# Two-layer hybrid transformer step with MLA, GQA, pooling and gated FFN

A Trainium2 kernel in Tile, and a series of changes to it. Each change is traced through the code, then its result is given.

Each of two layers normalises 640 tokens into `self.h`, feeds MLA, GQA and pooling branches from it, projects them back into the residual `x`, and then runs a gated convolutional feed-forward network in chunks of 9, 8 and 5 blocks. The operands of the dense products are split into high and low F32R tiles, and each block of such a product is three accumulating matmuls over columns 0:320 and 320:640 of the tokens. `norm` is a generator kept in `self.late`: its statistics are emitted after one half of a projection, and the writes of `self.h` follow while the other half is being multiplied, or in `finish`. Weights pass through three `ws` staging slots into two `wh` and two `wl` slots, into the 22 shared `g` slots, or into tiles of the phase. The framework derives all waits from the order in which the code reads and writes tiles, and gives each tag its slots in the order of first writes.

## The inputs

The reference program's inputs, by name, type and shape:

~~~text
x_prompt: float32 [1, 128, 1024]
x_sample: float32 [1, 512, 1024]
c: float32 [1, 1024]
cache_mla_ckv: float32 [1, 2, 128, 128]
cache_mla_krope: float32 [1, 2, 128, 32]
cache_gqa_k: float32 [1, 2, 128, 2, 64]
cache_gqa_v: float32 [1, 2, 128, 2, 64]
c_ctx: float32 [1024]
w_ada: float32 [2, 1024, 6144]
b_ada: float32 [2, 6144]
g_norm_mix: float32 [2, 1024]
w_in: float32 [2, 1024, 4768]
g_q_a: float32 [2, 256]
w_q_b: float32 [2, 256, 768]
g_kv_a: float32 [2, 128]
w_kv_b: float32 [2, 128, 1024]
g_q_gqa: float32 [2, 64]
g_k_gqa: float32 [2, 64]
w_pool: float32 [2, 4, 128, 128]
pool_scale: float32 [2, 512]
w_br_a: float32 [2, 512, 1024]
w_br_b: float32 [2, 512, 1024]
w_br_c: float32 [2, 512, 1024]
w_out: float32 [2, 1024, 1024]
g_norm_ffn: float32 [2, 1024]
w_up: float32 [2, 1024, 5632]
conv_w: float32 [2, 3, 2816]
conv_b: float32 [2, 2816]
w_down: float32 [2, 2816, 1024]
g_final: float32 [1024]
~~~

## The kernel

This version passes the check below. Parts that the changes do not touch are left out, as marked.

~~~python
from contextlib import ExitStack
import numpy as np
import concourse.bass as bass
import concourse.tile as tile
from concourse import mybir
from concourse._compat import with_exitstack
F32 = mybir.dt.float32
F32R = mybir.dt.float32r
I32 = mybir.dt.int32
AF = mybir.ActivationFunctionType
ALU = mybir.AluOpType
AX = mybir.AxisListType
PSUM = bass.MemoryType.PSUM
DRAM = bass.MemoryType.DRAM
L = 2
D = 1024
KT = 8
P = 128
CTX = 128
LAT = 512
T = CTX + LAT
NK = T + 128
HT = T // 2
GRID_W = 64
EPS = 1e-6
THETA = 10000.0
HEADS = 8
DFF = 2816
NF = DFF // P
CHUNKS = (9, 8, 5)
WINDOWS = (2, 4, 8, 16)
C_QA, C_CKV, C_KR, C_GQ, C_GK, C_GV, C_POOL, C_GATE = 0, 256, 384, 416, 928, 1056, 1184, 1696
PW = 664
RSQRT_SEED = float(0x5F3759DF - 0x400000)
_INS = [
# ... lines 36 to 40 left out
_OUTS = [
# ... lines 42 to 92 left out
    def __init__(self, parts):
        self.parts = [WPart(p) for p in parts]
    def __iter__(self):
        return iter(self.parts)
class WPart:
    def __init__(self, tiles):
        self.tiles = tiles
    def __getitem__(self, at):
        return self.tiles[at[1]][:, at[2]]
class Feed:
    def __init__(self, *gens):
        self.gens = list(gens)
    def __iter__(self):
        return self
    def __next__(self):
        while self.gens:
            c = next(self.gens[0], None)
            if c is not None:
                return c
            self.gens.pop(0)
        raise StopIteration
class Kern:
    def __init__(self, tc, ins, outs, st):
        self.tc, self.nc, self.i, self.o = tc, tc.nc, ins, outs
        pool = lambda name, **k: st.enter_context(tc.tile_pool(name=name, bufs=1, **k))
# ... lines 118 to 123 left out
        self.hh, self.hl = [self.pg.tile([P, KT, T], F32R, name=t) for t in ("hh", "hl")]
# ... lines 125 to 130 left out
    def nm(self, s):
        self.n += 1
        return f"{s}_{self.n}"
    def phase(self, name):
        self.ph_name = name
        if self.ph is not None:
            self.ph.release()
            self.ph = None
        if name:
            self.ph = self.tc.alloc_tile_pool(name=self.nm(name), bufs=1, reuse_waits="tile")
    def psum(self, mode):
        if mode != self.psum_mode:
            if self.pp is not None:
                self.pp.release()
            self.psum_mode = mode
            if mode is None:
                return
            self.pp = self.tc.alloc_tile_pool(name=self.nm("ps" + mode), bufs=1, space=PSUM, reuse_waits="tile")
        self.dense_tag = "mm" if mode == "dense" else "d"
    def g(self, cols=T, dt=F32, name="g", x=False):
        n = NX.get(self.ph_name)
        if x and n:
            return self.ph.tile([P, PW], dt, tag="gx", bufs=n, name=self.nm(name))[:, :cols]
        return self.pg.tile([P, T], dt, tag="g", bufs=NG, name=self.nm(name))[:, :cols]
    def kt(self, cols=NK, dt=F32, name="k"):
        return self.ph.tile([P, NK], dt, tag="k", bufs=6 if self.ph_name == "A" else 5, name=self.nm(name))[:, :cols]
    def pt2(self, tag, bufs):
        return self.pp.tile([P, 2, 512], F32, tag=tag, bufs=bufs, name=self.nm(tag))
    def pt1(self, tag, bufs):
        return self.pp.tile([P, 512], F32, tag=tag, bufs=bufs, name=self.nm(tag))
    def mm(self):
        return self.pt2("mm", 3) if self.psum_mode == "dense" else self.pt2("s", 2)
    def sm(self):
        return self.pt1("sm", 2) if self.psum_mode == "dense" else self.pt1("o", 1)
    def small(self, cols, tag, bufs=2):
        return self.pc.tile([P, cols], F32, tag=tag, bufs=bufs, name=self.nm(tag))
    def weights(self, src, kt, n, h=None, out=None):
        nc = self.nc
        sz = kt * n
        ws = self.pw.tile([P, 1024], F32, tag="ws", bufs=NWS, name=self.nm("ws"))
        wh, wl = out or [self.pw.tile([P, 1024], F32R, tag=t, bufs=2, name=self.nm(t)) for t in ("wh", "wl")]
        if h is None:
            nc.sync.dma_start(ws[:, :sz].rearrange("p (k n) -> p k n", k=kt), src)
        else:
            for k in range(kt):
                nc.sync.dma_start(ws[:, k * n:k * n + n].rearrange("p (h d) -> p h d", h=h), src[:, k])
        self.split(ws[:, :sz], out=(wh[:, :sz], wl[:, :sz]))
        return (wh[:, :sz].rearrange("p (k n) -> p k n", k=kt), wl[:, :sz].rearrange("p (k n) -> p k n", k=kt))
    def weights3(self, src):
        ws = self.pw.tile([P, 1024], F32, tag="ws", bufs=NWS, name=self.nm("ws"))
        self.nc.sync.dma_start(ws.rearrange("p (k n) -> p k n", k=KT), src)
        hl = [self.split(ws[:, c:c + 512], out=[self.g(512, F32R, "w3") for _ in range(2)]) for c in (0, 512)]
        return WList([[hl[k // 4][b][:, P * (k % 4):P * (k % 4) + P] for k in range(KT)] for b in range(2)])
    def wsrc(self, name, l, r0, kt, c0, n):
        return self.i[name][l, r0:r0 + kt * P, c0:c0 + n].rearrange("(k p) n -> p k n", p=P)
    def win(self, l, c0, n=P):
        return self.weights(self.wsrc("w_in", l, 0, KT, c0, n), KT, n)
    def split(self, src, out=None):
        nc = self.nc
        hi, lo = out if out is not None else (self.g(dt=F32R, name="hi"), self.g(dt=F32R, name="lo"))
        nc.scalar.activation(hi, src, AF.Copy)
        nc.vector.tensor_tensor(lo, src, hi.bitcast(F32), ALU.subtract)
        return hi, lo
    def dense(self, w, acts, ev, m=P, wcol=0, tag=None):
        nc = self.nc
        wh, wl = w
        n = len(acts)
        tag = tag or self.dense_tag
        whole = tag != "d"
        for part in ((0, 1),) if whole else ((0,), (1,)):
            self.tiles += 1
            ps = self.mm() if whole else self.pt1("d", 1)
            for k, (ah, al) in enumerate(acts):
                a, b = wh[:, k, wcol:wcol + m], wl[:, k, wcol:wcol + m]
                for lhsT, r, first, last in ((a, ah, k == 0, False), (a, al, False, False), (b, ah, False, k == n - 1)):
                    for h in part:
                        dst = ps[:m, h, :HT] if whole else ps[:m, :HT]
                        nc.tensor.matmul(dst, lhsT, r[:, HT * h:HT * h + HT], start=first, stop=last)
                if k < n - 1:
                    yield 408 * len(part)
            if whole:
                ev(ps[:m, :, :HT], None)
            else:
                ev(ps[:m, :HT], part[0])
            self.tiles -= 1
            yield 408 * len(part)
    def dense_half(self, ps, w, acts, h, wcol=0, ev=None):
        nc = self.nc
        wh, wl = w
        n = len(acts)
        for k, (ah, al) in enumerate(acts):
            a, b = wh[:, k, wcol:wcol + P], wl[:, k, wcol:wcol + P]
            for lhsT, r, first, last in ((a, ah, k == 0, False), (a, al, False, False), (b, ah, False, k == n - 1)):
                nc.tensor.matmul(ps, lhsT, r[:, HT * h:HT * h + HT], start=first, stop=last)
            if k < n - 1:
                yield 408
        if ev:
            ev(ps, h)
        yield 408
    def dense_first(self, jobs):
        ps = [self.mm() for _ in jobs]
        gens = []
        for h in range(2):
            gens = [self.dense_half(p[:, h, :HT], w, self.h, h, ev=ev) for p, (w, ev) in zip(ps, jobs)]
            if h == 0:
                for g in gens:
                    yield from g
                self.finish()
        while gens:
            for g in list(gens):
                c = next(g, None)
                if c is None:
                    gens.remove(g)
                else:
                    yield c
    def finish(self):
        if self.late is not None:
            self.all(self.late)
            self.late = None
    @staticmethod
    def half(ap, h=None):
        return ap.rearrange("p (a b) -> p a b", a=2) if h is None else ap[:, HT * h:HT * h + HT]
    @staticmethod
    def pieces(h):
        out = []
        for s, a, b, hh in ((0, 0, CTX, 0), (1, CTX, HT, 0), (1, HT, T, 1)):
            if h is None or h == hh:
                sl = slice(a - HT * hh, b - HT * hh)
                out.append((s, slice(a, b), (slice(None), hh, sl) if h is None else (slice(None), sl)))
        return out
    def stat(self, ps, sq, var, first, last, half=None):
        c0 = 0 if half is None else 2 * half
        for n in range(4 if half is None else 2):
            q = c0 + n
            self.nc.tensor.matmul(
                ps[32 * q:32 * q + 32, :160], self.seln[:, var, :], sq[:, 160 * n:160 * n + 160],
                start=first, stop=last, tile_position=(0, 32 * q),
            )
    def rsqrt(self, ps, half=None):
        nc = self.nc
        rows = slice(0, P) if half is None else slice(64 * half, 64 * half + 64)
        if half != 1:
            self.rs = [self.small(160, n, 1) for n in ("rs_v", "rs_r", "rs_t")]
        v, r, t = (a[rows] for a in self.rs)
        nc.vector.tensor_scalar(v, ps[rows, :160], EPS, 0.5, ALU.add, ALU.mult)
        to = []
        for q in range(rows.start // 32, rows.stop // 32):
            s = slice(32 * q - rows.start, 32 * q - rows.start + 32)
            to.append((self.rdiag[32 * q:32 * q + 32, 160 * q:160 * q + 160], s))
        self.newton(v, r, t, to)
        return self.rdiag
    def newton(self, v, r, t, to=None):
        nc = self.nc
        nc.vector.tensor_scalar(r.bitcast(I32), v.bitcast(I32), 1, None, ALU.logical_shift_right)
        nc.vector.tensor_scalar(r.bitcast(I32), r.bitcast(I32), -1.0, RSQRT_SEED, ALU.mult, ALU.add)
        for it in range(3):
            nc.vector.tensor_tensor(t, r, r, ALU.mult)
            nc.vector.tensor_tensor(t, t, v, ALU.mult)
            for dst, s in to if to and it == 2 else [(r, slice(None))]:
                nc.vector.scalar_tensor_tensor(dst, t[s], 1.5, r[s], ALU.subtract, ALU.mult, reverse0=True)
    def bcast(self, r, var):
        ps = self.mm()
        for h in range(2):
            self.nc.tensor.matmul(
                ps[:, h, :HT], self.selb[:, var, :], r[:, HT * h:HT * h + HT], start=True, stop=True)
        return ps[:, :, :HT]
    def setup(self):
        nc, i = self.nc, self.i
        ct = lambda name, shape: self.pc.tile(shape, F32, name=name)
# ... lines 300 to 308 left out
        for k in range(KT):
            for v in (0, 1):
                self.wa[v, k] = self.ada_w(0, v, k, self.ph, "wa", 11)
            if k < 5:
                a = self.ph.tile([P, D], F32, tag="xt", bufs=5, name=self.nm("xt"))
# ... lines 314 to 340 left out
        def columns(k, n):
            ps = self.mm()[:, 0]
            nc.tensor.transpose(ps[:, :n], rows[k][0:n], self.ident[:n, :n])
            cols[k] = ct("cols" + k, [P, n])
            nc.vector.tensor_copy(cols[k], ps[:, :n])
# ... lines 346 to 373 left out
        for k in range(KT):
            for a in ada:
                next(a)
            if k < 5:
                self.all(tokens(k))
            if k == 1:
                columns("A", 112)
# ... lines 381 to 398 left out
        for a in ada:
            self.all(a)
        for h in range(2):
            ps = self.sm()
            for j in range(KT):
                self.x_stat(j, ps, h)
            self.finish()
            self.late = self.norm(h, ps, self.sca[0], self.mod[0][:, 0:8])
            next(self.late)
    def ada_w(self, l, v, k, pool, tag, bufs):
        w = pool.tile([P, D], F32, tag=tag, bufs=bufs, name=self.nm("wa"))
        self.nc.sync.dma_start(w, self.i["w_ada"][l, P * k:P * k + P, D * v:D * v + D])
        return w
    def ada(self, l, v):
        nc = self.nc
        ps = self.sm()
        self.open = True
        for k in range(KT):
            w = self.wa.pop((v, k), None) if l == 0 else None
            if w is None:
                w = self.ada_w(l, v, k, self.pw, "ws", NWS)
            wv = w.rearrange("p (t q j) -> p t q j", q=4, j=32)
            for q in range(4):
                nc.tensor.matmul(
                    ps[32 * q:32 * q + 32, :256], self.csil[:, k, :], wv[:, :, q, :],
                    start=k == 0, stop=k == KT - 1, tile_position=(0, 32 * q),
                )
            yield 520
# ... lines 427 to 433 left out
        if v in (1, 4):
            dst, gg = (self.sca[l], self.g_mix[l]) if v == 1 else (self.scf[l], self.g_ffn[l])
            nc.vector.scalar_tensor_tensor(
                dst, m, 1.0, gg.unsqueeze(2).to_broadcast([P, 8, 2]), ALU.add, ALU.mult
            )
        if v in (2, 5):
            nc.vector.tensor_scalar((self.g1h if v == 2 else self.g2h)[l], m, 0.5, None, ALU.mult)
        self.open = False
        yield 0
    def x_stat(self, j, ps, h):
        sq = self.g(HT, name="sq")
        self.nc.scalar.activation(sq, self.half(self.x[j], h), AF.Square)
        self.stat(ps, sq, 0, j == 0, j == KT - 1, h)
    def norm(self, h, ps, sc, sh):
        r = self.rsqrt(ps, h)
        yield
        b = self.sm()[:, :HT]
        self.nc.tensor.matmul(b, self.selb[:, 0, :], r[:, HT * h:HT * h + HT], start=True, stop=True)
        if h == 0:
            self.rb = self.g(name="rb")
        self.nc.scalar.activation(self.half(self.rb, h), b, AF.Copy)
        yield from self.modulate(sc, sh, h)
    def modulate(self, sc, sh, h):
        nc = self.nc
        o = HT * h
        for j in range(KT):
            t = self.g(HT, name="ht")
            hh, hl = self.h[j]
            for s, sl, _ in self.pieces(h):
                tl = slice(sl.start - o, sl.stop - o)
                nc.vector.scalar_tensor_tensor(
                    t[:, tl], self.x[j][:, sl], sc[:, j, s:s + 1], self.rb[:, sl], ALU.mult, ALU.mult)
                nc.scalar.activation(hh[:, sl], t[:, tl], AF.Identity, bias=sh[:, j, s:s + 1])
                nc.vector.scalar_tensor_tensor(
                    hl[:, sl], t[:, tl], sh[:, j, s:s + 1], hh[:, sl].bitcast(F32), ALU.add, ALU.subtract)
            yield
    def residual(self, j, ps, h, gate):
        for s, xs, pi in self.pieces(h):
            self.nc.vector.scalar_tensor_tensor(
                self.x[j][:, xs], ps[pi], gate[:, j, s:s + 1], self.x[j][:, xs], ALU.mult, ALU.add)
    def rope_tab(self, tab):
        out = []
        for k in ("cos", "sin"):
            t = self.g(LAT, name=k)
            self.nc.sync.dma_start(t, self.i[f"k_{k}{tab}"])
            out.append(t)
        self.tab = out
    def rope(self, a, swap, n=P):
        nc = self.nc
        cos, sin = self.tab
        lat = a[:n, CTX:T]
        t = self.g(LAT, name="rope", x=True)
        nc.vector.stream_shuffle(t[:n], lat, [j ^ swap for j in range(32)])
        nc.vector.tensor_tensor(lat, lat, cos[:n], ALU.mult)
        nc.vector.tensor_tensor(t[:n], t[:n], sin[:n], ALU.mult)
        nc.vector.tensor_tensor(lat, lat, t[:n], ALU.add)
    def out_tr(self, src, n, dst):
        nc = self.nc
        ps = self.sm()
        nc.tensor.transpose(ps[:, :n], src, self.ident[:n, :n])
        t = self.small(P, "otr")
        nc.scalar.activation(t[:, :n], ps[:, :n], AF.Copy)
        nc.sync.dma_start(dst, t[:, :n])
    def in_tr(self, src, n, dst):
        nc = self.nc
        t = self.small(P, "itr")
        nc.sync.dma_start(t[:, :n], src)
        ps = self.sm()
        nc.tensor.transpose(ps[:n, :P], t[:, :n], self.ident)
        nc.vector.tensor_copy(dst, ps[:n, :P])
    def soft(self, p, s, st):
        nc = self.nc
        nc.vector.tensor_reduce(st[:, 0:1], s, axis=AX.XY if len(s.shape) == 3 else AX.X, op=ALU.max, negate=True)
        nc.scalar.activation(self.half(p) if len(s.shape) == 3 else p, s, AF.Exp, bias=st[:, 0:1], accum_out=st[:, 1:2])
        nc.vector.reciprocal(st[:, 2:3], st[:, 1:2])
        nc.gpsimd.tensor_scalar(p, p, st[:, 2:3], 1.0, ALU.mult, ALU.mult)
    def ptiles(self):
        return (self.ph.tile([P, 5, 256], F32R, tag="pth", bufs=2, name=self.nm("pth")),
                self.ph.tile([P, 5, 256], F32R, tag="ptl", bufs=1, name=self.nm("ptl")))
    def to_pt(self, pieces, hi, lo):
        nc = self.nc
        pt = self.pt1("pt", 2)
        for t, p in enumerate(pieces):
            nc.tensor.transpose(pt[:, P * t:P * t + P], p, self.ident)
        v = pt[:, :len(pieces) * P]
        if len(hi.shape) == 3:
            v = v.rearrange("p (t q) -> p t q", q=hi.shape[2])
        nc.scalar.activation(hi, v, AF.Copy)
        nc.vector.tensor_tensor(lo, v, hi.bitcast(F32), ALU.subtract)
    def o_add(self, o, dst, row0):
        nc = self.nc
        n = dst.shape[1]
        ob = 64 - row0
        tmp = self.g(n, name="otmp", x=True)
        rs = slice(row0, row0 + 64)
        nc.scalar.activation(tmp[rs], o[ob:ob + 64, :n], AF.Copy)
        nc.vector.tensor_tensor(dst[rs], o[rs, :n], tmp[rs], ALU.add)
    def attend(self, pairs, res):
        nc = self.nc
        units = []
        for j in range(len(pairs)):
            units.append((j, None, None))
            units += [(j, a, q) for a in range(2) for q in range(4)]
        got, state = {}, {}
        def score(n):
            j, a, q = units[n]
            if a is None:
                got[j] = yield from pairs[j]()
                state["r%d" % j] = self.g(name="ao", x=self.ph_name == "B")
            sc, vl = got[j]
            s = self.mm()
            if a is None:
                sf = s[:, 0, :256]
                for b in range(2):
                    sc[b](sf[:, P * b:P * b + P], slice(0, CTX), slice(0, CTX))
                p = self.g(256, name="p", x=True)
                for b in range(2):
# ... lines 551 to 561 left out
        def trans(n):
# ... lines 563 to 576 left out
            if q % 2:
                self.to_pt([x[:, 4 * P:T] for x in (state.pop(n - 1), state.pop(n))], hi[:, 4, :], lo[:, 4, :])
                yield 218
        def value(n):
            j, a, q = units[n]
            sc, vl = got[j]
            if a is None:
                hl = state["pt%d" % n]
                o = self.sm()
                for b in range(2):
                    ob = o[:, P * b:P * b + P]
                    nc.tensor.matmul(ob, vl[b](0), hl[0][:, 0, P * b:P * b + P], start=True, stop=False)
                    nc.tensor.matmul(ob, vl[b](0), hl[1][:, 0, P * b:P * b + P], start=False, stop=True)
                for b in range(2):
                    self.o_add(o[:, P * b:P * b + P], state["r%d" % j][:, 0:CTX], 64 * b)
                yield 430
                return
            if q % 2 == 0:
                return
            hl = state.pop("pt%d" % n)
            if q == 1:
                state["o"] = self.sm()
            u = q // 2
            for t in range(5):
                for r in range(2):
                    nc.tensor.matmul(
                        state["o"][:, 256 * u:256 * u + 256], vl[a](t + 1), hl[r][:, t, :],
                        start=t == 0 and r == 0, stop=t == 4 and r == 1)
            yield 1090
            if q == 3:
                self.o_add(state.pop("o"), state["r%d" % j][:, CTX:T], 64 * a)
                if a == 1:
                    res.append(state.pop("r%d" % j))
# ... lines 610 to 617 left out
    def gqa_raw(self, l, raw):
        nc = self.nc
        for n, c0 in enumerate([C_GK] + [C_GQ + P * j for j in range(4)] + [C_GV]):
            a = self.g(name="graw")
            raw.append(a)
            yield from self.dense(
                self.win(l, c0), self.h, lambda ps, h, a=a: nc.scalar.activation(self.half(a, h), ps, AF.Copy))
    def gqa_prep(self, l, raw):
        nc, i = self.nc, self.i
# ... lines 627 to 633 left out
        yield 1500
        pt = self.mm().rearrange("p a b -> p (a b)")
        for t in range(5):
            nc.tensor.transpose(pt[:, P * t:P * t + P], raw[5][:, P * t:P * t + P], self.ident)
# ... lines 638 to 642 left out
        v = self.ph.tile([P, 1536], F32R, tag="v", bufs=1, name=self.nm("v"))
# ... lines 644 to 648 left out
        yield 550
        k = self.kt(name="gk")
        nc.vector.scalar_tensor_tensor(
            self.half(k[:, :T]), self.half(raw[0]), self.g_kg[l], self.bcast(r, 6), ALU.mult, ALU.mult)
# ... lines 653 to 655 left out
        kd = []
        for a in self.split(k, out=(self.kt(dt=F32R, name="kh"), self.kt(dt=F32R, name="kl"))):
            b = self.kt(dt=F32R, name="kd1")
            af, bf = a.bitcast(F32), b.bitcast(F32)
            nc.sync.dma_start(bf[64:128], af[64:128])
            nc.sync.dma_start(bf[0:64], af[64:128])
            nc.sync.dma_start(af[64:128], af[0:64])
            kd.append((a, b))
        yield 1300
        for j in range(4):
# ... lines 666 to 673 left out
    def gqa_stack(self, j):
        nc = self.nc
        u, w = self.split(self.gq[0][j])
        y = self.g(dt=F32R, name="y")
        uf, wf, yf = u.bitcast(F32), w.bitcast(F32), y.bitcast(F32)
        nc.sync.dma_start(yf[64:128], uf[64:128])
        nc.sync.dma_start(yf[0:64], wf[64:128])
        nc.sync.dma_start(uf[64:128], wf[0:64])
        self.gqs[j] = (u, y)
    def gqa_pair(self, j):
        nc = self.nc
        _, kd, v = self.gq
        if j < 3:
            self.gqa_stack(j + 1)
        kv = j // 2
        def score(ps, qsl, ksl, qq):
            nc.tensor.matmul(ps, qq[:, qsl], kd[0][kv][:, ksl], start=True, stop=False)
            nc.tensor.matmul(ps, qq[:, qsl], kd[1][kv][:, ksl], start=False, stop=True)
        vl = lambda t: v[:, P * (2 * t + kv):P * (2 * t + kv) + P]
        return [lambda ps, qsl, ksl, a=a: score(ps, qsl, ksl, a) for a in self.gqs[j]], [vl, vl]
        yield
    def mla_prep(self, l):
        nc, i = self.nc, self.i
        self.rope_tab("m")
        ps_n = self.sm()
        raw = []
        ws = [self.weights3(self.wsrc("w_in", l, 0, KT, C_CKV, P))] + [self.win(l, C_QA + P * n) for n in range(2)]
        jobs = []
        for n in range(3):
            a = self.g(name="qraw") if n < 2 else self.kt(name="ckvraw")
            sq = self.g(name="qsq")
            def ev(ps, h, a=a, sq=sq, n=n):
                nc.scalar.activation(self.half(sq, h), ps, AF.Square)
                nc.vector.tensor_copy(self.half(a[:, :T], h), ps)
                if h:
                    self.stat(ps_n, sq, (1, 1, 2)[n], n == 0, n == 2)
            jobs.append((ws[(1, 2, 0)[n]], ev))
            raw.append(a)
        self.all(self.dense_first(jobs))
        self.spill()
        yield 6000
        r = self.rsqrt(ps_n)
        kr = self.kt(name="kr")
        yield from self.dense(
            self.win(l, C_KR, 32), self.h,
            lambda ps, h: nc.scalar.activation(self.half(kr[:32, :T], h), ps, AF.Copy), m=32)
        self.out_tr(kr[:32, 0:CTX], 32, self.o[3][0, l])
        self.rope(kr, 8, 32)
        self.in_tr(i["cache_mla_krope"][0, l], 32, kr[:32, T:NK])
        krh, krl = self.kt(dt=F32R, name="krh"), self.kt(dt=F32R, name="krl")
        self.split(kr[:32], out=(krh[:32], krl[:32]))
        ckv = raw[2]
        nc.vector.scalar_tensor_tensor(
            self.half(ckv[:, :T]), self.half(ckv[:, :T]), self.g_kv[l], self.bcast(r, 1), ALU.mult, ALU.mult)
        self.out_tr(ckv[:, 0:CTX], P, self.o[2][0, l])
        self.in_tr(i["cache_mla_ckv"][0, l], P, ckv[:, T:NK])
        cc = self.split(ckv, out=[self.ph.tile([P, NK], F32R, tag=t, bufs=1, name=self.nm(t)) for t in ("ch", "cl")])
        yield 1500
        rq = self.bcast(r, 0)
        qn = []
        for n in range(2):
            nc.vector.scalar_tensor_tensor(
                self.half(raw[n]), self.half(raw[n]), self.g_qa[l][:, n:n + 1], rq, ALU.mult, ALU.mult)
            qn.append(self.split(raw[n]))
        kk = [[self.kt(dt=F32R, name="kk") for _ in range(2)] for _ in range(2)]
        qq = [[self.g(dt=F32R, name="qq") for _ in range(2)] for _ in range(2)]
        zr = (slice(96, 128), slice(0, 32))
# ... lines 741 to 751 left out
    def mla_qrope(self, l, g):
        nc = self.nc
        cc, qn, kk, qq, rr = self.ml
        wqb = self.i["w_q_b"][l].rearrange("(k p) (h d) -> p k h d", p=P, d=96)
        w = self.weights(wqb[:, :, 4 * g:4 * g + 4, 64:96], 2, P, h=4)
        qf = self.g(name="qrf", x=True)
        yield from self.dense(
            w, qn, lambda ps, h: nc.scalar.activation(self.half(qf, h), ps, AF.Copy))
        self.rope(qf, 8)
        self.mqr[g] = self.split(qf)
    def mla_pair(self, l, j):
        nc, i = self.nc, self.i
# ... lines 764 to 767 left out
        wkv = i["w_kv_b"][l].rearrange("p (h s d) -> p h s d", s=2, d=64)
        wq = self.weights(wqb[:, :, 2 * j:2 * j + 2, 0:64], 2, P, h=2)
        wk = self.weights(wkv[:, 2 * j:2 * j + 2, 0, :].unsqueeze(1), 1, P, h=2)
        if j % 2 == 0:
            gsl = slice(4 * (j // 2), 4 * (j // 2) + 4)
        qr = self.mqr[j // 2]
        def evq(ps, h):
            for a in range(2):
                rows = nr[a]
                nc.scalar.activation(self.half(qq[a][0][rows], h), ps[rows], AF.Copy)
                nc.vector.tensor_tensor(
                    self.half(qq[a][1][rows], h), ps[rows], self.half(qq[a][0][rows].bitcast(F32), h), ALU.subtract)
        yield from self.dense(wq, qn, evq, tag="s")
        for a in range(2):
            s0 = 32 * (2 * (j % 2) + a)
            for b in range(2):
                nc.sync.dma_start(qq[a][b].bitcast(F32)[rr[a]], qr[b].bitcast(F32)[s0:s0 + 32])
        ps = self.mm()
        for h in range(2):
            ks = slice(384 * h, 384 * h + 384)
# ... lines 788 to 791 left out
        for a in range(2):
            rows = nr[a]
            kv2 = lambda t: t[rows].rearrange("p (a b) -> p a b", a=2)
            nc.scalar.activation(kv2(kk[a][0]), ps[rows, :, :384], AF.Copy)
            nc.vector.tensor_tensor(kv2(kk[a][1]), ps[rows, :, :384], kv2(kk[a][0]).bitcast(F32), ALU.subtract)
        if j % 2 == 0:
            w = self.weights(wkv[:, gsl, 1, :].unsqueeze(1), 1, 256, h=4)
            v = self.mv = self.ph.tile([P, 3072], F32R, tag="v", bufs=1, name=self.nm("v"))
# ... lines 800 to 814 left out
        def score(ps, qsl, ksl, a):
            nc.tensor.matmul(ps, qq[a][0][:, qsl], kk[a][0][:, ksl], start=True, stop=False)
            nc.tensor.matmul(ps, qq[a][0][:, qsl], kk[a][1][:, ksl], start=False, stop=False)
            nc.tensor.matmul(ps, qq[a][1][:, qsl], kk[a][0][:, ksl], start=False, stop=True)
        scores = [lambda ps, qsl, ksl, a=a: score(ps, qsl, ksl, a) for a in range(2)]
        vls = [lambda t, c=P * (2 * (j % 2) + a): v[:, 512 * t + c:512 * t + c + P] for a in range(2)]
        return scores, vls
    def pool_mix(self, l, res):
        nc = self.nc
        late = None
        for gi, win in enumerate(WINDOWS):
            u = self.g(PW, name="pu", x=True)
            for c0 in (0, 136, 656):
                nc.gpsimd.memset(u[:, c0:c0 + 8], 0.0)
            def ev(ps, h):
                for s, xs, pi in self.pieces(h):
                    o = 8 if s == 0 else 16
                    nc.scalar.activation(u[:, xs.start + o:xs.stop + o], ps[pi], AF.Copy)
            yield from self.dense(self.win(l, C_POOL + P * gi), self.h, ev)
            cur, step, n = u, 1, PW
            while step < win:
                nxt = self.g(PW, name="psum", x=True)
                n -= step
                nc.vector.tensor_tensor(nxt[:, :n], cur[:, 0:n], cur[:, step:step + n], ALU.add)
                cur, step = nxt, step * 2
            hw = win // 2
            for o in (8 - hw, 144 - hw):
                nc.vector.tensor_tensor(cur[:, o:o + hw], cur[:, o:o + hw], self.edgel[:, gi, 0:hw], ALU.mult)
            if hw > 1:
                for o in (136 - win + 1, 656 - win + 1):
                    nc.vector.tensor_tensor(cur[:, o:o + hw - 1], cur[:, o:o + hw - 1], self.edger[:, gi, 0:hw - 1], ALU.mult)
            p = self.g(name="pooled", x=True)
            for d0, o, m in ((0, 8, CTX), (CTX, 144, LAT)):
                nc.vector.scalar_tensor_tensor(
                    p[:, d0:d0 + m], cur[:, o - hw:o - hw + m], 1.0 / win, u[:, o:o + m], ALU.mult, ALU.subtract)
            pl = self.split(p, out=(self.g(dt=F32R, name="phi", x=True), self.g(dt=F32R, name="plo", x=True)))
            if late is not None:
                yield from late
            late = self.pool_out(l, gi, pl, res)
        yield from self.gate(l, 2, 0)
        yield from late
    def pool_out(self, l, gi, pl, res):
        nc = self.nc
        w = self.weights(self.i["w_pool"][l, gi:gi + 1].rearrange("g p n -> p g n"), 1, P)
        hi, lo = self.g(dt=F32R, name="chi"), self.g(dt=F32R, name="clo")
        sc = self.pscale[l][:, gi:gi + 1]
        def ev2(ps, h):
            nc.scalar.activation(self.half(hi, h), ps, AF.Copy, scale=sc)
            nc.vector.scalar_tensor_tensor(
                self.half(lo, h), ps, sc, self.half(hi.bitcast(F32), h), ALU.mult, ALU.subtract)
        res.append((hi, lo))
        yield from self.dense(w, [pl], ev2)
    def gate(self, l, bi, j):
        th = self.g(name="th", x=True)
        self.th[bi, j] = th
        yield from self.dense(
            self.win(l, C_GATE + D * bi + P * j), self.h,
            lambda ps, h: self.nc.scalar.activation(self.half(th, h), ps, AF.Tanh, scale=0.5))
    def branch(self, l, bi, wname, acts, m, first=False):
        nc = self.nc
        wb = None
        for j in range(KT):
            if (bi, j) not in self.th:
                yield from self.gate(l, bi, j)
            th = self.th.pop((bi, j))
            if j % 2 == 0:
                wb = self.weights(self.wsrc(wname, l, 0, 4, P * j, 256), 4, 256)
            if first:
                m.append(self.g(name="m"))
            dst = m[j] if first else th
            def ev(ps, h):
                nc.vector.scalar_tensor_tensor(self.half(dst, h), self.half(th, h), 1.0, ps, ALU.add, ALU.mult)
                if not first:
                    a = m[j] if h is None else self.half(m[j], h)
                    b = th if h is None else self.half(th, h)
                    nc.vector.tensor_tensor(a, a, b, ALU.add)
            yield from self.dense(wb, acts, ev, wcol=P * (j % 2))
    def project(self, srcs, kt, acts, gate, after, put, stat):
        ws = []
        for h in range(2):
            st = self.sm()
            for j in range(KT):
                while len(ws) < min(j + 4, KT):
                    ws.append(self.weights(srcs(len(ws)), kt, P, out=put(len(ws))))
                yield from self.dense_half(
                    self.mm()[:, h, :HT], ws[j], acts, h, ev=lambda ps, h: self.residual(j, ps, h, gate))
                stat(j, st, h)
                if j and self.late is not None:
                    next(self.late, None)
            self.finish()
            self.late = after(h, st)
            next(self.late)
    def out_proj(self, l, m, after):
        mh = [self.split(a, out=b) for a, b in zip(m, self.h)]
        put = lambda j: [self.ph.tile([P, D], F32R, tag="wr", bufs=16, name=self.nm("wr")) for _ in range(2)]
        yield from self.project(
            lambda j: self.wsrc("w_out", l, 0, KT, P * j, P), KT, mh, self.g1h[l], after, put, self.x_stat)
    def ffn(self, l, after, stat):
        nc = self.nc
        f0 = 0
        fa = lambda cols, tag: self.ph.tile([P, 644], F32, tag=tag, bufs=2, name=self.nm(tag))[:, :cols]
        cw = self.conv_w[l]
        wup = lambda c0: self.weights(self.wsrc("w_up", l, 0, KT, c0, P), KT, P)
        def gate(f):
            gp = fa(643, "gp")
            for c0 in (0, 129, 642):
                nc.gpsimd.memset(gp[:, c0:c0 + 1], 0.0)
            u2 = self.g(name="u2")
            def ev(ps, h):
                for s, xs, pi in self.pieces(h):
                    nc.scalar.activation(gp[:, xs.start + 1 + s:xs.stop + 1 + s], ps[pi], AF.Copy)
                if h == 0:
                    return
                y, th = fa(641, "y"), fa(641, "fth")
                nc.vector.tensor_scalar(
                    y, gp[:, 0:641], cw[:, 0, f:f + 1], self.conv_b[l][:, f:f + 1], ALU.mult, ALU.add)
                nc.vector.scalar_tensor_tensor(y, gp[:, 1:642], cw[:, 1, f:f + 1], y, ALU.mult, ALU.add)
                nc.vector.scalar_tensor_tensor(y, gp[:, 2:643], cw[:, 2, f:f + 1], y, ALU.mult, ALU.add)
                nc.scalar.activation(th, y, AF.Tanh, scale=0.5)
                nc.vector.scalar_tensor_tensor(u2[:, 0:CTX], th[:, 0:CTX], 1.0, y[:, 0:CTX], ALU.add, ALU.mult)
                nc.vector.scalar_tensor_tensor(u2[:, CTX:T], th[:, 129:641], 1.0, y[:, 129:641], ALU.add, ALU.mult)
            return u2, ev
        def value(u2):
            return lambda ps, h: nc.vector.tensor_tensor(self.half(u2, h), self.half(u2, h), ps, ALU.mult)
        u = lambda: self.ph.tile([P, T], F32R, tag="u", bufs=20, name=self.nm("u"))
        for ci, nf in enumerate(CHUNKS):
            us = []
            for f in range(f0, f0 + nf):
                if f == 0:
                    ws = [self.weights3(self.wsrc("w_up", l, 0, KT, DFF, P)), wup(0), wup(P)]
                    a, b = gate(0), gate(1)
                    held = []
                    yield from self.dense_first(
                        [(ws[1], a[1]), (ws[2], b[1]), (ws[0], lambda ps, h: held.append((ps, h)))])
                    for ps, h in held:
                        value(a[0])(ps, h)
                    u2 = a[0]
                else:
                    if f == 1:
                        u2 = b[0]
                    else:
                        u2, ev = gate(f)
                        yield from self.dense(wup(P * f), self.h, ev)
                    w = wup(DFF + P * f)
                    if f == NF - 1:
                        us.append([u(), u()])
                        for h in range(2):
                            yield from self.dense_half(self.mm()[:, h, :HT], w, self.h, h, ev=value(u2))
                            self.split(self.half(u2, h), out=[self.half(a, h) for a in us[-1]])
                        continue
                    yield from self.dense(w, self.h, value(u2))
                us.append(self.split(u2, out=[u(), u()]))
            src = lambda j: self.wsrc("w_down", l, P * f0, nf, P * j, P)
            if ci < len(CHUNKS) - 1:
                for j in range(KT):
                    ws = [self.weights(src(j)[:, k:k + n], n, P) for k, n in ((0, 8), (8, nf - 8)) if n > 0]
                    w = [[w[b][:, k % 8] for w in ws for k in range(w[b].shape[1])] for b in range(2)]
                    yield from self.dense(WList(w), us, lambda ps, h: self.residual(j, ps, h, self.g2h[l]))
            else:
                put = lambda j: (u(), self.g(dt=F32R, name="wdl"))
                yield from self.project(src, nf, us, self.g2h[l], after, put, stat)
            f0 += nf
    def spill(self):
        self.xd = self.pd.tile([KT, P, T], F32, name=self.nm("xd"), tag="xd")
        for j in range(KT):
            self.nc.sync.dma_start(self.xd[j], self.x[j])
        self.x = None
    def unspill(self):
        self.x = [self.g(name="x") for _ in range(KT)]
        for j in range(KT):
            self.nc.sync.dma_start(self.x[j], self.xd[j])
    def fin_stat(self, j, ps, h):
        sq = self.g(384, name="sq")
        self.nc.scalar.activation(sq[:, :HT], self.half(self.x[j], h), AF.Square)
        v = sq.rearrange("p (b q t) -> p b q t", b=3, q=4)
        for q in range(4):
            n = 3 if q < 2 else 2
            self.nc.tensor.matmul(
                ps[32 * q:32 * q + 32, :32 * n], self.seln[:, 0, :], v[:, :n, q, :],
                start=j == 0, stop=j == KT - 1, tile_position=(0, 32 * q))
    def final(self, h, st):
        nc = self.nc
        if h == 0:
            self.rs = [self.small(160, n, 1) for n in ("rs_v", "rs_r", "rs_t")]
            nc.gpsimd.memset(self.rs[0][64:P, 64:96], 1.0)
            self.gdiag = self.ph.tile([P, D], F32, tag="gd", bufs=1, name="gdiag")
            for j in range(KT):
                nc.gpsimd.tensor_scalar(
                    self.gdiag[:, P * j:P * j + P], self.ident, self.g_fin[:, j:j + 1], 1.0, ALU.mult, ALU.mult)
# ... lines 1004 to 1010 left out
        pss = []
        for c0, n in blocks:
            ps = self.mm()
            for j in range(KT):
                nc.tensor.matmul(
                    ps[:n, j // 4, P * (j % 4):P * (j % 4) + P], self.x[j][:, HT * h + c0:HT * h + c0 + n],
                    self.gdiag[:, P * j:P * j + P], start=True, stop=True)
            pss.append(ps)
        nc.vector.transpose(t, r)
        lat = self.o[1][0]
        for b, (c0, n) in enumerate(blocks):
            o = self.pw.tile([P, D], F32, tag="ws", bufs=NWS, name=self.nm("yo"))
            s = t[:n, 32 * b:32 * b + 1]
            dst = self.o[0][0] if h + b == 0 else lat[HT * h + c0 - CTX:HT * h + c0 - CTX + n]
            nc.scalar.activation(o[:n, 0:512], pss[b][:n, 0], AF.Copy, scale=s)
            nc.sync.dma_start(dst[:, 0:512], o[:n, 0:512])
# ... lines 1027 to 1029 left out
    @staticmethod
    def all(gen):
        for _ in gen:
            pass
    def rest(self, side):
        while self.tiles:
            next(side)
        self.dense_tag = "s"
        self.all(side)
    @staticmethod
    def along(main, side, share):
        a = b = 0.0
        for c in main:
            a += c
            while b < share * a:
                d = next(side, None)
                if d is None:
# ... lines 1047 to 1094 left out
NG = 22
NX = {"A": 7, "B": 11}
NWS = 3
SHARE_P = 0.35
SHARE_A = 0.38
SHARE_B = 1.0
@with_exitstack
def hybrid_step(ctx: ExitStack, tc, ins, outs):
    Kern(tc, ins, outs, ctx).run()
def kernel(**inputs):
# ... lines 1105 to 1110 left out
    for name, a in given.items():
        arrays[f"in_{name}"] = a
        ins[name] = nc.dram_tensor(f"in_{name}", a.shape, mybir.dt.from_np(a.dtype), kind="ExternalInput").ap()
    outs = [nc.dram_tensor(f"out_{n}", s, F32, kind="ExternalOutput").ap() for n, s in enumerate(_OUTS)]
# ... lines 1115 to 1119 left out
~~~

## The check

Each version is built for the chip and then run in the instruction-level simulator with its race detector on. The run must end, and the outputs must be finite and agree with the reference within bounds. A version can fail by a data race (a PSUM bank conflict among them), a semaphore race, a deadlock, NaN or inf, wrong values, a read of memory that it has not written, or a refusal by the build. The simulator fills memory that was never written with NaN and refuses most reads of bytes that still belong to an earlier tile. Tile gives a tile its slot at its first write; tiles of one tag take their slots in the order in which the code first writes them, while other ready work may be reordered; a deadlock over slots is found when the kernel is built.

## Change 1, to the kernel above

~~~diff
--- before.py
+++ after.py
@@ -452,7 +452,7 @@
         if h == 0:
             self.rb = self.g(name="rb")
         self.nc.scalar.activation(self.half(self.rb, h), b, AF.Copy)
-        yield from self.modulate(sc, sh, h)
+        self.modulate(sc, sh, h)
     def modulate(self, sc, sh, h):
         nc = self.nc
         o = HT * h
@@ -466,7 +466,6 @@
                 nc.scalar.activation(hh[:, sl], t[:, tl], AF.Identity, bias=sh[:, j, s:s + 1])
                 nc.vector.scalar_tensor_tensor(
                     hl[:, sl], t[:, tl], sh[:, j, s:s + 1], hh[:, sl].bitcast(F32), ALU.add, ALU.subtract)
-            yield
     def residual(self, j, ps, h, gate):
         for s, xs, pi in self.pieces(h):
             self.nc.vector.scalar_tensor_tensor(
@@ -899,9 +898,8 @@
                 yield from self.dense_half(
                     self.mm()[:, h, :HT], ws[j], acts, h, ev=lambda ps, h: self.residual(j, ps, h, gate))
                 stat(j, st, h)
-                if j and self.late is not None:
-                    next(self.late, None)
-            self.finish()
+                if j == 2:
+                    self.finish()
             self.late = after(h, st)
             next(self.late)
     def out_proj(self, l, m, after):
@@ -957,9 +955,10 @@
                         yield from self.dense(wup(P * f), self.h, ev)
                     w = wup(DFF + P * f)
                     if f == NF - 1:
+                        ps = self.mm()
                         us.append([u(), u()])
                         for h in range(2):
-                            yield from self.dense_half(self.mm()[:, h, :HT], w, self.h, h, ev=value(u2))
+                            yield from self.dense_half(ps[:, h, :HT], w, self.h, h, ev=value(u2))
                             self.split(self.half(u2, h), out=[self.half(a, h) for a in us[-1]])
                         continue
                     yield from self.dense(w, self.h, value(u2))
~~~

The change turns `modulate` into a plain function that `norm` calls, has `project` call `finish` once after `j == 2` instead of stepping `self.late` per column, and gives the last `f` one `ps` for both halves. Two things are to be checked: whether every write of `self.h` is emitted before the matmuls that read it, and whether each half of `ps` is complete when `value(u2)` reads it.

`norm` keeps its own `yield` after `r = self.rsqrt(ps, h)`, so `next(self.late)` still stops there. `modulate` has no `yield` left, so the call `self.modulate(sc, sh, h)` runs all eight columns when `finish` drains `norm`. `project` sets `self.late` after the `h == 0` columns, and at `h == 1`, `j == 2`, `finish` emits the writes of `self.h` columns 0:320. The five columns still to come read `r[:, HT * h:HT * h + HT]`, which is 320:640, and all half-0 matmuls stand earlier. The `norm` of the second half is drained by `dense_first` between its halves, ahead of its first read of 320:640. Every write precedes its readers.

`ps` is `[P, 2, 512]` in F32, so each half fills one 2 KiB bank. `dense_half` sets `start` on the first of its 24 matmuls and calls `ev` after the last. By the Trainium skill's PSUM page, a starting matmul clears written bits only in its own bank, so half 1 leaves half 0 alone. `value(u2)` reads a complete sum both times.

Verdict: it passes the check.

Result: the version passed the check.

## Change 2, on top of change 1

~~~diff
--- before.py
+++ after.py
@@ -696,9 +696,8 @@
         self.rope_tab("m")
         ps_n = self.sm()
         raw = []
-        ws = [self.weights3(self.wsrc("w_in", l, 0, KT, C_CKV, P))] + [self.win(l, C_QA + P * n) for n in range(2)]
         jobs = []
-        for n in range(3):
+        for n, c0 in enumerate((C_QA, C_QA + P, C_CKV)):
             a = self.g(name="qraw") if n < 2 else self.kt(name="ckvraw")
             sq = self.g(name="qsq")
             def ev(ps, h, a=a, sq=sq, n=n):
@@ -706,7 +705,7 @@
                 nc.vector.tensor_copy(self.half(a[:, :T], h), ps)
                 if h:
                     self.stat(ps_n, sq, (1, 1, 2)[n], n == 0, n == 2)
-            jobs.append((ws[(1, 2, 0)[n]], ev))
+            jobs.append((self.win(l, c0) if n < 2 else self.weights3(self.wsrc("w_in", l, 0, KT, c0, P)), ev))
             raw.append(a)
         self.all(self.dense_first(jobs))
         self.spill()
@@ -893,8 +892,8 @@
         for h in range(2):
             st = self.sm()
             for j in range(KT):
-                while len(ws) < min(j + 4, KT):
-                    ws.append(self.weights(srcs(len(ws)), kt, P, out=put(len(ws))))
+                if h == 0:
+                    ws.append(self.weights(srcs(j), kt, P, out=put(j)))
                 yield from self.dense_half(
                     self.mm()[:, h, :HT], ws[j], acts, h, ev=lambda ps, h: self.residual(j, ps, h, gate))
                 stat(j, st, h)
@@ -939,11 +938,10 @@
             us = []
             for f in range(f0, f0 + nf):
                 if f == 0:
-                    ws = [self.weights3(self.wsrc("w_up", l, 0, KT, DFF, P)), wup(0), wup(P)]
                     a, b = gate(0), gate(1)
                     held = []
-                    yield from self.dense_first(
-                        [(ws[1], a[1]), (ws[2], b[1]), (ws[0], lambda ps, h: held.append((ps, h)))])
+                    yield from self.dense_first([
+                        (wup(0), a[1]), (wup(P), b[1]), (self.weights3(self.wsrc("w_up", l, 0, KT, DFF, P)), lambda ps, h: held.append((ps, h)))])
                     for ps, h in held:
                         value(a[0])(ps, h)
                     u2 = a[0]
@@ -953,15 +951,7 @@
                     else:
                         u2, ev = gate(f)
                         yield from self.dense(wup(P * f), self.h, ev)
-                    w = wup(DFF + P * f)
-                    if f == NF - 1:
-                        ps = self.mm()
-                        us.append([u(), u()])
-                        for h in range(2):
-                            yield from self.dense_half(ps[:, h, :HT], w, self.h, h, ev=value(u2))
-                            self.split(self.half(u2, h), out=[self.half(a, h) for a in us[-1]])
-                        continue
-                    yield from self.dense(w, self.h, value(u2))
+                    yield from self.dense(wup(DFF + P * f), self.h, value(u2))
                 us.append(self.split(u2, out=[u(), u()]))
             src = lambda j: self.wsrc("w_down", l, P * f0, nf, P * j, P)
             if ci < len(CHUNKS) - 1:
~~~

The change builds the weights where their jobs are listed, loads one weight per column in `project` during `h == 0`, and handles the last `f` like the others. Two things are to be checked: whether the three jobs of `dense_first` keep their `wh`, `wl` and `g` weight tiles through both halves, and whether every `ws[j]` made at `h == 0` still holds its weights at `h == 1`.

`win` and `wup` each write one `wh` and one `wl`, so two jobs fill exactly the two slots of each tag. The third job's `weights3` writes four `w3` tiles of tag `g`. In `mla_prep` these stand beside eight `x`, two rope tables, three `qsq`, two `qraw` and one `rb`: 20 of 22 slots, with two left for `ht`. A tile keeps its slot until its last reader, here a half-1 matmul. `self.all(self.dense_first(jobs))` emits both halves before any later weight of `mla_prep`, and in `ffn` the weight for `f == 1` also stands after them. The jobs keep their weights.

In `out_proj`, `put` gives two `wr` tiles per column, and 8 × 2 equals `bufs=16`. In `ffn` it gives one `u` and one `g`: eight `u` join the 5 × 2 tiles of `us`, 18 of 20, and eight `wdl` join eight `x` in 22. Each holds `kt * n` = 5 × 128 = 640 columns, the full tile. The readers at `h == 1` keep every `ws[j]` in place, and the last `f` now goes through `dense` and one whole `split`.

Verdict: it passes the check.

Result: the version passed the check.

## Change 3, on top of change 2

~~~diff
--- before.py
+++ after.py
@@ -938,10 +938,11 @@
             us = []
             for f in range(f0, f0 + nf):
                 if f == 0:
+                    ws = [self.weights3(self.wsrc("w_up", l, 0, KT, DFF, P)), wup(0), wup(P)]
                     a, b = gate(0), gate(1)
                     held = []
-                    yield from self.dense_first([
-                        (wup(0), a[1]), (wup(P), b[1]), (self.weights3(self.wsrc("w_up", l, 0, KT, DFF, P)), lambda ps, h: held.append((ps, h)))])
+                    yield from self.dense_first(
+                        [(ws[1], a[1]), (ws[2], b[1]), (ws[0], lambda ps, h: held.append((ps, h)))])
                     for ps, h in held:
                         value(a[0])(ps, h)
                     u2 = a[0]
~~~

The change moves the three weight loads at `f == 0` in `ffn` ahead of the `gate` calls, with `weights3` first. Two things are to be checked: whether `ws[1]`, `ws[2]` and `ws[0]` reach the jobs whose columns they hold, and whether the four `w3` tiles and two `wh`/`wl` pairs get slots in the new order of first writes.

`ws` is built as `weights3` at column `DFF`, then `wup(0)`, then `wup(P)`. The job list pairs `ws[1]` with `a[1]` from `gate(0)`, `ws[2]` with `b[1]` from `gate(1)`, and `ws[0]` with the function that fills `held`. Columns 0 and `P` of `w_up` are the gate columns of `f` 0 and 1, and `DFF` is the value column of `f` 0, which `value(a[0])` multiplies into `a[0]`. `WPart` returns `self.tiles[at[1]][:, at[2]]`, so `wh[:, k, wcol:wcol + P]` selects block `k` of 128 columns. Each job meets its own columns.

The three loads fill the three `ws` slots, and each `ws` tile is free once its splits have read it. The four `w3` tiles are now written before the two pairs: with eight `x`, one `rb` and two `u2` they make 15 of the 22 `g` slots, and `ht` passes through the remainder. `u2` is first written in `ev` at half 1, and `gp` has its own two slots in the phase pool. The two `wup` calls fill the two `wh` and two `wl` slots, with no third request in `ffn` before `dense_first` ends.

Verdict: it passes the check.

Result: the version passed the check.

## Change 4, on top of change 2

~~~diff
--- before.py
+++ after.py
@@ -466,6 +466,7 @@
                 nc.scalar.activation(hh[:, sl], t[:, tl], AF.Identity, bias=sh[:, j, s:s + 1])
                 nc.vector.scalar_tensor_tensor(
                     hl[:, sl], t[:, tl], sh[:, j, s:s + 1], hh[:, sl].bitcast(F32), ALU.add, ALU.subtract)
+            yield
     def residual(self, j, ps, h, gate):
         for s, xs, pi in self.pieces(h):
             self.nc.vector.scalar_tensor_tensor(
@@ -892,8 +893,8 @@
         for h in range(2):
             st = self.sm()
             for j in range(KT):
-                if h == 0:
-                    ws.append(self.weights(srcs(j), kt, P, out=put(j)))
+                while len(ws) < min(j + 4, KT):
+                    ws.append(self.weights(srcs(len(ws)), kt, P, out=put(len(ws))))
                 yield from self.dense_half(
                     self.mm()[:, h, :HT], ws[j], acts, h, ev=lambda ps, h: self.residual(j, ps, h, gate))
                 stat(j, st, h)
@@ -938,10 +939,11 @@
             us = []
             for f in range(f0, f0 + nf):
                 if f == 0:
+                    ws = [self.weights3(self.wsrc("w_up", l, 0, KT, DFF, P)), wup(0), wup(P)]
                     a, b = gate(0), gate(1)
                     held = []
-                    yield from self.dense_first([
-                        (wup(0), a[1]), (wup(P), b[1]), (self.weights3(self.wsrc("w_up", l, 0, KT, DFF, P)), lambda ps, h: held.append((ps, h)))])
+                    yield from self.dense_first(
+                        [(ws[1], a[1]), (ws[2], b[1]), (ws[0], lambda ps, h: held.append((ps, h)))])
                     for ps, h in held:
                         value(a[0])(ps, h)
                     u2 = a[0]
~~~

The change adds a `yield` to the loop of `modulate`, loads weights up to three columns ahead in `project`, and builds the `f == 0` weights in `ffn` before the gates. Two things are to be checked: whether the call of `modulate` in `norm` emits the writes of `self.h`, and whether the weights loaded ahead through `put` find slots without waiting on later work.

`modulate` now contains `yield`, so calling it only builds a generator object. In the version it starts from, `norm` ends with the plain statement `self.modulate(sc, sh, h)`, with neither `yield from` nor a loop, and the object is dropped unrun. `norm` has its own `yield`, so `next(self.late)` and `finish` still succeed: the statistics, the broadcast and `rb` are emitted, but `nc.scalar.activation(hh[:, sl], ...)` and the `hl` line after it never are.

`setup` sends both halves through this `norm`. The only other printed writer of `self.h` is the split in `out_proj`, which takes the branch sums `m` that are themselves computed from `self.h`. The first product over `self.h`, as in `dense_first` of `mla_prep`, therefore takes `ah` at `k == 0` from an `hh` that holds nothing. The check fails a version for that read.

The loads ahead in `project` need 8 × 2 = 16 `wr` tiles in 16 slots, or 8 + 10 = 18 `u` in 20 and 8 + 8 `wdl` and `x` in 22, so these tiles find slots without waiting on later work. The first layer's matmul reads unwritten `hh`.

Verdict: it reads memory that it has not written, or goes out of bounds.

Result: the version read memory that it had not written, or went out of bounds.

~~~text
RuntimeError: Attempt to read data for sbuf tensor hh_66 (id: 6) accessed memory that's uninitialized
~~~

## Change 5, on top of change 2

~~~diff
--- before.py
+++ after.py
@@ -897,8 +897,9 @@
                 yield from self.dense_half(
                     self.mm()[:, h, :HT], ws[j], acts, h, ev=lambda ps, h: self.residual(j, ps, h, gate))
                 stat(j, st, h)
-                if j == 2:
-                    self.finish()
+                if j and self.late is not None:
+                    next(self.late, None)
+            self.finish()
             self.late = after(h, st)
             next(self.late)
     def out_proj(self, l, m, after):
~~~

The change makes `project` step `self.late` after each column from `j == 1` and call `finish` after the last column, instead of finishing at `j == 2`. Two things are to be checked: whether the `sm` tile that `norm` takes at its new place gets a slot beside `st`, and whether `self.late` is exhausted before `after(h, st)` replaces it.

`st` of half 0 is an `sm` tile, read by `rsqrt` when `next(self.late)` runs after the `h == 0` columns. `st` of half 1 is first written by `stat(0, st, 1)` after column 0. At `j == 1` the new line steps `norm`, whose `b = self.sm()[:, :HT]` is the third first write of the tag in `project`. It takes the slot of the first `st`, whose only remaining reader is that `rsqrt`, already emitted and waiting on nothing from half 1. Two slots suffice for `st` and `b`. The writes of `self.h` that follow cover 0:320, while columns 2 to 7 of this half multiply 320:640.

`modulate` has no `yield` here, so this one step runs `norm` to its end. At `j` 2 to 7, `next(self.late, None)` on the exhausted generator returns `None` and emits nothing. `self.finish()` after the loop iterates whatever a longer generator has left and sets `self.late = None`, for any number of yields. Only then does `self.late = after(h, st)` replace it. At `h == 0` in `out_proj`, `self.late` is `None` since `dense_first` of `mla_prep` drained it.

Verdict: it passes the check.

Result: the version passed the check.

## Change 6, on top of change 1

~~~diff
--- before.py
+++ after.py
@@ -452,7 +452,7 @@
         if h == 0:
             self.rb = self.g(name="rb")
         self.nc.scalar.activation(self.half(self.rb, h), b, AF.Copy)
-        self.modulate(sc, sh, h)
+        yield from self.modulate(sc, sh, h)
     def modulate(self, sc, sh, h):
         nc = self.nc
         o = HT * h
@@ -466,6 +466,7 @@
                 nc.scalar.activation(hh[:, sl], t[:, tl], AF.Identity, bias=sh[:, j, s:s + 1])
                 nc.vector.scalar_tensor_tensor(
                     hl[:, sl], t[:, tl], sh[:, j, s:s + 1], hh[:, sl].bitcast(F32), ALU.add, ALU.subtract)
+            yield
     def residual(self, j, ps, h, gate):
         for s, xs, pi in self.pieces(h):
             self.nc.vector.scalar_tensor_tensor(
~~~

The change makes `modulate` a generator again, with a `yield` per column, and has `norm` delegate to it by `yield from`. Two things are to be checked: whether every holder of `self.late` runs it to its end before `self.h` is read, and whether the `finish` at `j == 2` in `project` writes only parts of `self.h` that the remaining matmuls do not read.

`yield from self.modulate(sc, sh, h)` runs the body of `modulate` whenever `norm` is iterated, and its eight new yields only divide it. `setup` and `project` call `next(self.late)` once, which stops at the `yield` after `rsqrt`, ahead of `modulate`. The rest is run by `finish`, whose `self.all` loops `for _ in gen` to exhaustion. `setup` calls it before making the half-1 `norm`, `project` at `j == 2`, and `dense_first` after its half-0 products. So 0:320 of `self.h` is written before `dense_first` begins, and 320:640 before its half-1 matmuls.

In `out_proj` the acts `mh` are the tiles of `self.h` themselves. At `h == 0`, `self.late` is `None`, because `dense_first` in `mla_prep` drained it. At `h == 1`, `j == 2`, `finish` runs `modulate` for half 0, whose `pieces(0)` are 0:128 and 128:320. Columns 3 to 7 still multiply columns 320:640 of `r`, and every matmul over 0:320 stands earlier in the code, so these writes wait for those reads. No remaining operand is overwritten, and of `x`, `modulate` reads only columns that half 0 has completed.

Verdict: it passes the check.

Result: the version passed the check.

## Change 7, on top of change 2

~~~diff
--- before.py
+++ after.py
@@ -951,7 +951,14 @@
                     else:
                         u2, ev = gate(f)
                         yield from self.dense(wup(P * f), self.h, ev)
-                    yield from self.dense(wup(DFF + P * f), self.h, value(u2))
+                    w = wup(DFF + P * f)
+                    if f == NF - 1:
+                        us.append([u(), u()])
+                        for h in range(2):
+                            yield from self.dense_half(self.mm()[:, h, :HT], w, self.h, h, ev=value(u2))
+                            self.split(self.half(u2, h), out=[self.half(a, h) for a in us[-1]])
+                        continue
+                    yield from self.dense(w, self.h, value(u2))
                 us.append(self.split(u2, out=[u(), u()]))
             src = lambda j: self.wsrc("w_down", l, P * f0, nf, P * j, P)
             if ci < len(CHUNKS) - 1:
~~~

The change computes the value product of the last `f` by halves in `ffn`, with a separate `mm` tile and a separate `split` for each half. Two things are to be checked: whether both halves of the two `u()` tiles in `us[-1]` are written before `project` reads them, and whether each `self.mm()` gets a slot and holds its half until `value(u2)` has read it.

`us.append([u(), u()])` adds the pair before the loop, and `continue` skips the ordinary append, so `us` of the last chunk has five entries. In pass `h`, `value(u2)` multiplies `self.half(u2, h)`, and `split` writes `self.half(a, h)` of both tiles: 0:320, then 320:640, which covers `T` = 640. `u2` was filled by `ev` in `dense(wup(P * f), self.h, ev)` before either pass. `project` starts after both passes, and its `dense_half` unpacks `(ah, al)`, so each read finds its half written. The pair brings `us` to ten `u` tiles, and `put` adds eight: 18 of 20.

Each `self.mm()` is one of three two-bank tiles. The gate product's tile is released by its `ev`; the two value tiles use one bank each, bank 0 of the first and bank 1 of the second. `dense_half` issues 24 matmuls into its half, the last with `stop`, and only then calls `ev`, so `value(u2)` reads a complete sum. A tile keeps its slot until that read. The single `wh`/`wl` pair `w` is likewise held through the half-1 matmuls that read it.

Verdict: it passes the check.

Result: the version passed the check.

## Change 8, on top of change 2

~~~diff
--- before.py
+++ after.py
@@ -705,11 +705,10 @@
                 nc.vector.tensor_copy(self.half(a[:, :T], h), ps)
                 if h:
                     self.stat(ps_n, sq, (1, 1, 2)[n], n == 0, n == 2)
-            jobs.append((self.win(l, c0) if n < 2 else self.weights3(self.wsrc("w_in", l, 0, KT, c0, P)), ev))
+            jobs.append((self.win(l, c0), ev))
             raw.append(a)
-        self.all(self.dense_first(jobs))
+        yield from self.dense_first(jobs)
         self.spill()
-        yield 6000
         r = self.rsqrt(ps_n)
         kr = self.kt(name="kr")
         yield from self.dense(
@@ -941,7 +940,7 @@
                     a, b = gate(0), gate(1)
                     held = []
                     yield from self.dense_first([
-                        (wup(0), a[1]), (wup(P), b[1]), (self.weights3(self.wsrc("w_up", l, 0, KT, DFF, P)), lambda ps, h: held.append((ps, h)))])
+                        (wup(0), a[1]), (wup(P), b[1]), (wup(DFF), lambda ps, h: held.append((ps, h)))])
                     for ps, h in held:
                         value(a[0])(ps, h)
                     u2 = a[0]
~~~

The change loads the third weight of both `dense_first` job lists into `wh` and `wl`, and has `mla_prep` yield from `dense_first` instead of draining it. Two things are to be checked: whether two slots each of `wh` and `wl` can serve three weights used in both halves, and whether work interleaved at the new yields leaves `dense_first` its PSUM and weight slots until `spill`.

`self.win(l, c0)` runs for all three jobs of `mla_prep`, so three `wh` tiles ask for two slots. The first two are held until their half-1 matmuls, and the third waits for them. Half 1 needs `self.h` columns 320:640, which `finish` writes after the half-0 products. Those writes go through `ht` tiles of tag `g`, and tiles of one tag are first written in code order: `qsq` of job 2 stands before them, written by its `ev` at half 0 from a product that needs the third weight. In `ffn` the third `ev` only appends to `held`, but here a circle closes: third `wh`, release of the first, half-1 matmuls, writes in `finish`, `ht`, `qsq` of job 2, its half-0 matmuls, third `wh`.

The new yields add to this. `dense_first` yields 408 during half 0, before `finish`, and `along` steps its side generator while `b < share * a`. The printed generators over the layer's input, `pool_mix`, `gate` and `gqa_raw`, call `self.dense(self.win(...), self.h, ...)`, which reads both halves. If one of them is the side, its reads of 320:640 precede the writes of `finish`, which must wait for them, and its own `wh` is written later, so it queues behind the third.

That closes a second circle: third `wh`, release of the first, half-1 matmuls, writes in `finish`, interleaved matmuls, their `wh`, third `wh`. Those reads would also take columns not yet written; the build meets the deadlock first.

Verdict: it deadlocks.

Result: the version deadlocked.

~~~text
DeadlockException: Deadlock detected!
Tile wh_105_543 (needed by I-546, InstActivation from kernel.py::191) is waiting for a slot of tag 'wh' of pool 'w' (bufs=2); all of that tag's slots are held by wh_100_535, wh_95_527.
Tile itr_507_2805 (needed by I-2806, InstDMACopy from kernel.py::638) is waiting for a slot of tag 'itr' of pool 'const' (bufs=2); all of that tag's slots are held by itr_141_937, itr_148_955.
Tile ws_134_853 (needed by I-856, InstDMACopy from kernel.py::173) is waiting for a slot of tag 'ws' of pool 'w' (bufs=3); all of that tag's slots are held by ws_104_542, ws_111_555, ws_125_794.
If the tiles on a line above must be live at the same time, raise bufs= for their tag or give some of them another tag.
  line 1103, in kernel: with tile.TileContext(nc) as tc:
~~~
